# A change to a kernel

A Trainium2 kernel in raw Bass. Each change is traced through the code before it is run; then its result is given, and at the end why.

## The inputs

From the reference program:

~~~python
D_MODEL = 1024
BATCH = 1
SEQ = 256
DEPTH = 1
HEAD_DIM = 64
N_BRANCHES = 4
BRANCH_WIDTH = D_MODEL // 4
A_HEADS = BRANCH_WIDTH // HEAD_DIM
A_PATTERNS = ((128, 1), (512, 4), (2048, 16))
A_BLOCK = 128
B_HEADS = BRANCH_WIDTH // HEAD_DIM
B_LATENT = D_MODEL // 16
IDX_HEADS = 8
IDX_DIM = 32
TOPK_MAX = 256
TOPK_DIV = 4
Q_BLOCK = 128
C_HEADS = 4
C_KEY_DIM = 32
C_VAL_DIM = BRANCH_WIDTH // C_HEADS
C_GATE_RANK = 16
C_GATE_TAU = 16.0
C_CHUNK = 64
D_HEADS = 4
D_HEAD_SIZE = BRANCH_WIDTH // D_HEADS
D_DECAY_RANK = 16
D_ICLR_RANK = 16
D_GATE_RANK = 32
D_GN_EPS = 64e-5
D_IN_WIDTH = 3 * BRANCH_WIDTH + D_DECAY_RANK + D_ICLR_RANK + D_GATE_RANK
RPB_BUCKETS = 32
RPB_MAX_DIST = 2048
RPB_HEADS = A_HEADS + B_HEADS
MOE_GROUPS = 4
MOE_PER_GROUP = 8
MOE_EXPERTS = MOE_GROUPS * MOE_PER_GROUP
MOE_TOPK = 2
MOE_HIDDEN = 256
DN_ALPHA = (2 * DEPTH) ** 0.25
DN_BETA = (8 * DEPTH) ** -0.25
LN_EPS = 1e-5
IN_WIDTH = sum(w for _, w in IN_SPLITS)
DEPTH_2 = 2
GRID_W = 64
def setup_inputs(seed=0):
    out = dict(first_inputs(seed))
    for name, value in second_inputs(seed + 1).items():
        if name != "x":
            out[name + "_2"] = value
    return out
def setup_inputs(seed=0):
    import zlib
    import numpy as np
    out = dict(_drawn_inputs(seed))
    spreads = {}
    factors = {'b_kv_gain': 5.534,
     'c_a_up': 2.863,
     'c_norm_gain': 4.887,
     'd_w2': 4.626,
     'd_a0': 6.289,
     'd_k_k': 8.0,
     'd_k_a': 4.491,
     'd_gn_w': 6.473,
     'd_gn_b': 8.0,
     'ln_b': 3.063,
     'router_g_bias': 8.0,
     'router_e_bias': 7.97,
     'ctx_2': 5.646,
     'l0_q_gain_2': 8.0,
     'l0_k_gain_2': 8.0,
     'l0_rpb_2': 8.0,
     'l0_ln1_b_2': 2.796,
     'l0_conv_b_2': 8.0,
     'l0_ln2_b_2': 2.796,
     'l1_cq_gain_2': 8.0,
     'l1_ckv_gain_2': 8.0,
     'l1_w_uq_2': 5.625,
     'l1_ln1_b_2': 2.926,
     'l1_conv_b_2': 36.273,
     'l1_ln2_b_2': 2.868}
    for name, (base, spread) in spreads.items():
        noise = np.random.default_rng([zlib.crc32(name.encode()), seed]).standard_normal(out[name].shape)
        drawn = base * np.exp(spread * noise) if base else spread * noise
        out[name] = __import__('jax').numpy.asarray(drawn.astype(out[name].dtype))
    for name, factor in factors.items():
        out[name] = (out[name] * factor).astype(out[name].dtype)
    return out
~~~

## The kernel

This version passes the check below. Parts that the changes do not touch are left out, as marked.

~~~python
import math
from contextlib import ExitStack
import numpy as np
import concourse.bass as bass
from concourse import mybir
F32 = mybir.dt.float32
F32R = mybir.dt.float32r
I32 = mybir.dt.int32
ALU = mybir.AluOpType
ACT = mybir.ActivationFunctionType
AX = mybir.AxisListType
P = 128
D = 1024
KC = D // P
S = 256
NBANK = 8
RING = 6
SPLIT_RING = 3
BLOCKS = 8
TILE = BLOCKS * P
# ... lines 21 to 27 left out
EXPERTS = 32
SLOTS = 32
EXTRA = 2 * S // (SLOTS + 1)
MOE_BLOCKS = EXPERTS + EXTRA
# ... lines 32 to 104 left out
def early_stream():
    items, pair = [], 0
    for work in BESIDE.values():
        for w in work:
            if w[0] == "in":
                items += [("in", IN_BLOCKS.index(n)) for n in (w[1], IN_PAIRS.get(w[1])) if n]
            elif w[0] == "gate":
                items.append(("gate", 4 * w[1] + w[2]))
# ... lines 113 to 115 left out
    for m in range(KC + 1):
        if m < KC:
            items.append(("branch", m))
        if m:
            items.append(("out", m - 1))
    return items
def stream_plan():
    order = [("moe", 6 * (EXPERTS - 1))]
# ... lines 124 to 135 left out
def moe_blocks():
    order = [1, 0]
    for e in range(2, EXPERTS):
        order.append(e)
        if e % 2 == 0:
            order.append(EXPERTS + e // 2 - 1)
    assert len(order) == MOE_BLOCKS
    return order
def moe_stream():
    order, items = moe_blocks(), []
    for i, b in enumerate(order + [None]):
        if b is not None and 0 < b < EXPERTS:
            items += [(b, q) for q in range(4)]
# ... lines 149 to 163 stand in the diff
        out[name] = (at, n)
        at += n
# ... lines 166 to 173 stand in the diff
               ("bada0", 48), ("bada1", 48), ("q_gain", 1), ("k_gain", 1),
               ("l0ln1g", 8), ("l0ln1b", 8), ("l0ln2g", 8), ("l0ln2b", 8),
               ("l1ln1g", 8), ("l1ln1b", 8), ("l1ln2g", 8), ("l1ln2b", 8),
# ... lines 177 to 179 left out
CONST, NCONST = columns(CONST_ITEMS)
PARAM, NPARAM = columns(PARAM_ITEMS)
def build(nc, wall, consts, params, xin, ctxin, rpb_pad, out):
# ... lines 183 to 186 left out
    split_order += [first[st] + n for st in SPLIT for n in range(stage_tiles[st])]
    split_at = {t: i for i, t in enumerate(split_order)}
    whole_at = {t: i for i, t in enumerate(t for t in range(n_tiles) if t not in split_at)}
# ... lines 190 to 202 stand in the diff
        return t
    def split_until(t):
        if t >= moe0:
            return split_at[min(t + SPLIT_RING, run_end(t + 1)) - 1] + 1
        end = split_at[t]
        while end < split_at[t] + SPLIT_RING and split_order[end] < min(t + RING, moe0):
# ... lines 209 to 212 left out
    with ExitStack() as ctx:
# ... lines 214 to 218 left out
        def sem(name):
            if name not in sems:
                sems[name] = ctx.enter_context(nc.semaphore(name))
            return sems[name]
        ring = sb("ring", [P, RING, TILE])
        w_hi = sb("w_hi", [P, SPLIT_RING, TILE], F32R)
        w_lo = sb("w_lo", [P, SPLIT_RING, TILE], F32R)
        w_extra = nc.alloc_sbuf_tensor_at("w_extra", [P, 6, TILE], F32, offset=nc.sbuf_base - 4 * 2 * SPLIT_RING * TILE)
        con = sb("con", [P, NCONST])
        par = sb("par", [P, NPARAM])
        XC = sb("XC", [P, KC, 2 * S])
        XCR = nc.alloc_sbuf_tensor_at("XC_f32r", [P, KC, 2 * S], F32R, offset=nc.sbuf_base - 4 * KC * 2 * S)
        x_hi = XCR[:, :, S:2 * S]
        BIG = sb("BIG", [P, 3 * 4096])
        BIGR = as_f32r("BIG_f32r", 3 * 4096)
        lnst = sb("lnst", [P, 3, 512])
# ... lines 235 to 242 left out
        def c_(name):
            o, n = CONST[name]
            return con[:, o:o + n]
        def p_(name):
            o, n = PARAM[name]
            return par[:, o:o + n]
# ... lines 249 to 253 left out
            def take(self, *shape, region=None):
                n = int(np.prod(shape))
                a = (self.region if region is None else region)[:, self.at:self.at + n]
                self.at += n
                assert self.at <= self.size, (self.at, self.size)
                if len(shape) == 1:
                    return a
                names = "abcde"[:len(shape)]
                return a.rearrange(f"p ({' '.join(names)}) -> p {' '.join(names)}",
                                   **{k: v for k, v in zip(names[1:], shape[1:])})
        Z = BIG[:, 0:4096]
        SQ = BIG[:, 4096:8192]
        HB = BIG[:, 8192:12288]
        X1 = XC[:, :, 0:S]
# ... lines 268 to 287 left out
        dF = a1.take(7, S + 1)
        cond_st = Arena(AR, arena_n, arena_n - 32 * KC).take(KC, 32)
        ada_rows = Arena(AR, arena_n, arena_n - 32 * KC - 1024).take(2, 512)
        bA = Arena(BIG, 12288)
# ... lines 292 to 302 left out
        cC = Arena(BIG, 12288, c_at)
# ... lines 304 to 310 left out
        bD = Arena(BIG, 12288)
# ... lines 312 to 317 left out
        dU = Arena(BIG, 12288, bD.at)
# ... lines 319 to 332 left out
        def ln_bufs(which):
            n = LN_N[which]
            z = Z[:, 0:KC * n].rearrange("p (k t) -> p k t", k=KC)
            sq = (Z[:, 2048:4096] if which == "b" else SQ[:, 0:KC * n]).rearrange("p (k t) -> p k t", k=KC)
# ... lines 337 to 345 stand in the diff
        rt = aM.take(2, 12, 32)
        r_pos = aM.take(2, 2, 32)
        r_cnt = aM.take(6, 32)
        r_two = aM.take(4, 2)
        r_ov = aM.take(3, EXTRA, 32)
        r_few = aM.take(8, EXTRA)
        slot_of = aM.take(2, EXTRA)
        slot_gate = aM.take(2, EXTRA)
        f_starts = aM.take(MOE_BLOCKS)
        i_starts = aM.take(MOE_BLOCKS).bitcast(I32)
        i_experts = aM.take(EXTRA).bitcast(I32)
        i_needed = aM.take(EXTRA).bitcast(I32)
        sel = aM.take_f32r(2, 512)
        Xs = aM.take(KC, 2 * S + SLOTS)
        Xb = aM.take(2, KC, SLOTS)
        m_h = aM.take(P)
        m_sg = aM.take(2, SLOTS)
        m_hT = aM.take(2, 2, SLOTS)
# ... lines 364 to 369 stand in the diff
        def in_split(n):
            return [BIGR[:, o:o + KC * n].rearrange("p (k t) -> p k t", k=KC) for o in (8192, 4096)]
        a2 = Arena(AR, arena_n, 0, ARR)
# ... lines 373 to 411 left out
        y1_hi, y1_lo = [BIGR[:, o:o + 2048].rearrange("p (k t) -> p k t", k=KC) for o in (8192, 10240)]
        tq1 = SQ[:, 3072:4096].rearrange("p (a b) -> p a b", a=2)
        scr_t5 = nc.dram_tensor("t5_rows", [8, 16, 512], F32, kind="Internal").ap()
# ... lines 415 to 430 stand in the diff
        w_used = sem("split_tiles_used")
        def spec(q, k, v, bias=None, nk=S):
            return dict(q=q, k=k, v=v, bias=bias, nk=nk)
        att1, att2, att3 = [], [], []
        for br, (fq, fk, fv) in enumerate(((F["aq"], F["ak"], av), (F["bq"], None, vb))):
            for j in range(2):
                for i in range(2):
                    pair_ = []
                    for h in (2 * j, 2 * j + 1):
                        r = slice(64 * (h % 2), 64 * (h % 2) + 64)
                        k = fk[r, j, :] if br == 0 else F["ckv"][r, 0, :]
                        pair_.append(spec(fq[r, j, i * P:(i + 1) * P], k, [fv[:, t, h * 64:(h + 1) * 64] for t in range(2)],
                                          bias1[:, 4 * br + h, i, :]))
                    att1.append(pair_)
        for hp in range(8):
            for i in range(4):
                pair_ = []
                for h in (2 * hp, 2 * hp + 1):
# ... lines 449 to 453 left out
                    if i < 2:
                        b = na_bias[:, h - 8, i, :] if h >= 8 else None
                        pair_.append(spec(q[:, i * P:(i + 1) * P], kk, [V0[:, t, v0:v0 + 64] for t in range(4)], b, 512))
                    else:
                        pair_.append(spec(q[:, i * P:(i + 1) * P], kk[:, S:2 * S],
                                          [V0[:, t, v0:v0 + 64] for t in (2, 3)]))
                att2.append(pair_)
        for j in range(8):
            for i in range(2):
                att3.append([spec(None, None, [V1[:, t, h * 64:(h + 1) * 64] for t in range(4)], None, 512)
# ... lines 464 to 499 left out
        plan.append("ADA_BANKS")
# ... lines 501 to 538 left out
        plan.append("ALL_BANKS")
# ... lines 540 to 544 left out
        plan.append("EIGHT_BANKS")
        add(("mean", "a"), ("var", "a"), ("rs", "a"))
        add("rt", ("xt", 0, 0), "lg", *[("xt", t, half) for t in range(2) for half in range(2)][1:], "pos",
            *[("gx", k) for k in range(KC)])
        plan.append("MOE")
# ... lines 550 to 578 left out
        job, at, uses = {}, 0, [0] * NBANK
        moe_uses = None
        turn = NBANK
        for name in plan:
# ... lines 583 to 588 left out
            if name == "ALL_BANKS":
                turn = NBANK - 4
                for n in range(2 * ADA_GROUPS):
                    uses[ADA_BANK + n % 2] += 1
                    job[("ada", n)] = (ADA_BANK + n % 2, uses[ADA_BANK + n % 2])
                uses[MODS_BANK] += 1
                job["mods"] = (MODS_BANK, uses[MODS_BANK])
# ... lines 596 to 601 left out
            job[name] = (b, uses[b])
            at += 1
        def bank(eng, name):
            b, use = job[name]
            eng.wait_ge(bank_ready[b], use)
            return ps[b]
        def evacuated(eng, name):
            b, use = job[name]
            eng.wait_ge(bank_free[b], use)
        def frees(ins, name):
            ins.then_inc(bank_free[job[name][0]], 1)
# ... lines 613 to 616 left out
        def _(sp):
            for t in range(RING):
                if t == 1:
                    sp.wait_ge(x_landed[1], 16)
                sp.dma_start(ring[:, t, :], wall[t]).then_inc(w_ready[t], 16)
            t = RING
            stream = moe_stream()
            while t < n_tiles:
                old = t - RING
                place = split_at if old in split_at else whole_at
                freed = w_split if old in split_at else w_free
                end = min(run_end(old + 1) + RING, n_tiles)
                for edge in (moe0, moe1):
                    if t < edge:
                        end = min(end, edge)
                in_moe = moe0 <= t < moe1
                ahead = 6 if t >= moe1 else 0
                rounds = 0 if in_moe else (end - t) // RING
                if rounds > 1:
                    with sp.Fori(0, rounds) as r:
                        for q in range(RING):
                            sp.wait_ge(freed, r * RING + (place[old] + q + 1))
                            sp.dma_start(ring[:, (t + q) % RING, :], wall[r * RING + (t + ahead + q)])\
                                .then_inc(w_ready[(t + q) % RING], 16)
                    t += rounds * RING
                while t < end:
                    src = wall[t + ahead]
                    if in_moe:
                        b, q = stream[t - moe0]
                        src = wall[moe0 + 6 * b + q]
                        if t == moe0 + RING:
                            sp.wait_ge(w_used, last_split_use)
                            for part, (q, n) in enumerate(((0, 4), (4, 2))):
# ... lines 650 to 655 stand in the diff
                    elif before is not None:
                        sp.wait_ge(w_free, whole_at[before] + 1)
                    sp.dma_start(slot(t), src).then_inc(w_ready[slot_at[t]], 16)
# ... lines 659 to 666 stand in the diff
                diag = att1_diag if st == "att1" else att2_diag
                for p in range(len(att_pairs[st])):
                    gp_.wait_ge(sem("att_recip"), before_[st] // 2 + p + 1)
                    if p >= 2:
                        b, use = job[(st, "O", p - 2)]
                        gp_.wait_ge(bank_ready[b], use)
# ... lines 673 to 690 left out
            def z_total(which):
                z, _ = ln_bufs(which)
                acc = lnst[:, 2, 0:LN_N[which]]
# ... lines 694 to 707 left out
            def new_x(which):
                z, _ = ln_bufs(which)
# ... lines 710 to 729 left out
            for k in range(KC):
                evacuated(gp_, ("gx", k))
# ... lines 732 to 747 left out
        def _(pe):
            state = {"tile": None, "held": 1, "pending": None, "at": 0}
            def open_(name):
                b, use = job[name]
# ... lines 752 to 756 left out
                if use > 1:
                    pe.wait_ge(bank_free[b], use - 1)
                return ps[b]
            def mm(o, lhsT, rhs, start=True, stop=True, done=None, **kw):
                ins = nc.tensor.matmul(o, lhsT, rhs, start=start, stop=stop, **kw)
                note(ins, done)
            def note(ins, done):
                if done is not None:
                    ins.then_inc(bank_ready[job[done][0]], 1)
# ... lines 766 to 768 left out
            def release():
                if state["held"]:
                    free = w_used if state["tile"] in split_at else w_free
# ... lines 772 to 775 left out
                    state["pending"] = (free, state["held"] + more)
                    state["held"] = 0
            def tile(stage, n):
                t = place_of(stage, n)
                if t != state["tile"]:
# ... lines 781 to 787 left out
                    state["tile"], state["held"] = t, 1
# ... lines 789 to 801 left out
            def split_linear(name, stage, n0, nk, x, o, each=None):
                for k in range(nk):
# ... lines 804 to 808 left out
                    split_product(o, w, (n0 + k) % BLOCKS, x[0][:, k, :],
                                  x[1][k] if isinstance(x[1], list) else x[1][:, k, :], k == 0, k == nk - 1,
                                  bank_ready[job[name][0]] if k == nk - 1 else None)
# ... lines 812 to 815 left out
            def ada_pick():
# ... lines 817 to 820 left out
                for c in range(4):
                    o = b[:, 96 * l:96 * l + 96].rearrange("p (g h c s) -> p g h c s", g=ADA_GROUPS, h=2, c=4)
                    mm(o[:, g, :, c, :], ada_rows[:, n % 2, c * P:(c + 1) * P],
                       c_("pick").rearrange("p (h s) -> p h s", h=2),
                       done="mods" if n == 2 * ADA_GROUPS - 1 and c == 3 else None)
                ada["picked"] += 1
            def ada_pairs(count):
                for _ in range(count):
# ... lines 829 to 833 left out
                    b = ps[job[("ada", n)][0]]
# ... lines 835 to 844 left out
            def in_block(name):
# ... lines 846 to 851 left out
                for k in range(KC):
                    w = tile("in", n + k // 4)
                    cs = slice((k % 4) * S, (k % 4 + 1) * S)
                    for t in range(2):
                        ts = slice(t * P, (t + 1) * P)
                        split_sum(bs[t][:, 0:S], (x_hi[:, k, ts], x_lo[k][:, ts]), (w[0][:, cs], w[1][:, cs]),
                                  k == 0, k == KC - 1, bank_ready[job[("in", n + t)][0]] if k == KC - 1 else None)
            def gate_block(m, n):
                b = open_(("gt", m, n))
                w = tile("gate", 4 * m + n)
                for k in range(KC):
                    split_product(b[:, 0:S], w, k, x_hi[:, k, :], x_lo[k], k == 0, k == KC - 1,
                                  bank_ready[job[("gt", m, n)][0]] if k == KC - 1 else None)
# ... lines 865 to 873 left out
            def keys(j):
# ... lines 875 to 881 left out
                for k in range(2):
                    split_product(b, w, 4 * k + j % 4, ckv_hi[:, k, :], ckv_lo[:, k, :], k == 0, k == 1,
                                  bank_ready[job[("kT", j)][0]] if k else None)
                if j == 7:
                    release()
            def attention(st):
# ... lines 888 to 891 left out
                def key_scores(t, bs):
                    j, qs = t // 2, slice(t % 2 * P, (t % 2 + 1) * P)
                    both = []
                    for q in range(2):
# ... lines 896 to 899 left out
                        both.append([(qh, kl), (ql, kh), (qh, kh), (rh, kr_lo[rr, :]), (rl, kr_hi[rr, :]), (rh, kr_hi[rr, :])])
# ... lines 901 to 905 left out
                for t in range(n + 3):
# ... lines 907 to 935 left out
                    if 0 <= t - 2 < n:
                        b = open_((st, "O", t - 2))
                        pe.wait_ge(sem("att_diag"), before_[st] + 2 * (t - 1))
                        for q in range(2):
                            mm(b[64 * q:64 * q + 64, P:2 * P], c_("ones")[:, 0:64], diag[:, (2 * t - 4 + q) % 4, :],
# ... lines 941 to 947 left out
            def centre(which):
                n = LN_N[which]
                b = open_(("centre", which))
                pe.wait_ge(sem("z_added"), Z_ADDED[which] + 5)
# ... lines 952 to 958 stand in the diff
                z, sq = ln_bufs(which)
                release()
                if which in "ab":
                    b = open_(("mean", which))
                    for k in range(KC):
# ... lines 964 to 967 left out
                        mm(b[:, 0:n], c_("ones"), z[:, k, :], k == 0, k == KC - 1, ("mean", which) if k == KC - 1 else None)
                b = open_(("var", which))
                def squares(k):
                    pe.wait_ge(sem("var_in"), SQUARED[which] + k + 1)
                    for j in range(4):
                        mm(b[32 * j:32 * j + 32, 0:q], c_("ones")[:, 0:32], sq[:, k, j * q:(j + 1) * q], k == 0,
# ... lines 974 to 977 left out
                else:
                    late, delta = open_(("late", which)), open_(("delta", which))
                    def late_sum(k):
                        for j in range(4):
                            mm(late[32 * j:32 * j + 32, 0:q], c_("ones")[:, 0:32], z[:, k, j * q:(j + 1) * q],
                               k == KC - 2, k == KC - 1, ("late", which) if k == KC - 1 and j == 3 else None,
                               tile_position=(0, 32 * j))
                    def late_spread(k):
                        mm(delta[:, 0:n], c_("ones"), z[:, k, :], k == KC - 2, k == KC - 1,
# ... lines 987 to 1001 left out
                for j in range(4):
                    quarter = c_("heads_c")[:, 64 * j:64 * j + 64]
                    for half in range(2):
                        mm(b[64 * half:64 * half + 64, j * q:(j + 1) * q], quarter, lnst[:, 0, 0:q], True, True,
                           ("rs", which) if j == 3 and half else None, tile_position=(0, 64 * half))
            def split_pair(names, stage, n0, x, os, ready):
# ... lines 1008 to 1011 left out
                ws.append((w_hi[:, split_at[other] % SPLIT_RING, :], w_lo[:, split_at[other] % SPLIT_RING, :]))
                for k in range(KC):
                    pe.wait_ge(sem("h_split"), ready + k + 1)
                    for q in range(2):
                        split_product(os[q], ws[q], k, x[0][:, k, :], x[1][:, k, :], k == 0, k == KC - 1,
# ... lines 1017 to 1023 stand in the diff
                for m in range(2):
                    mm(b[:, m * S:(m + 1) * S], p_("lora")[r0:r0 + k, m * P:(m + 1) * P], small_act[r0:r0 + k, :],
                       done=name if m else None)
# ... lines 1027 to 1033 stand in the diff
                   done="iwt" if t else None, tile_position=(96, 0))
            beside("kk")
            b = open_("kkn")
# ... lines 1037 to 1072 left out
            for name, l, r_ in steps:
                if name in BESIDE:
                    beside(name)
                if name == "Z1":
# ... lines 1077 to 1080 left out
                    mm(b[0:8, :], p_("rpb_rows")[0:34, :], c_("buckets")[0:34, :], done="t5")
# ... lines 1082 to 1191 left out
            for m in range(KC + 1):
                if m < KC:
                    for half in range(2):
# ... lines 1195 to 1198 left out
                        for n in (2 * half, 2 * half + 1):
                            for k in range(2):
                                split_product(b[:, (n % 2) * S:(n % 2 + 1) * S], w, n * 2 + k, ys_hi[:, n, k, :],
                                              ys_lo[:, n, k, :], k == 0, k == 1,
                                              bank_ready[job[("br", m, half)][0]] if n % 2 and k == 1 else None)
                if m == 1:
                    out_banks = [open_(("out1", h)) for h in range(4)]
                if m:
# ... lines 1207 to 1209 left out
                    for o in range(KC):
                        split_product(out_banks[o // 2][:, (o % 2) * S:(o % 2 + 1) * S], w, o, mg_hi[:, k, :],
                                      mg_lo[:, k, :], k == 0 and o % 2 == 0, k == KC - 1 and o % 2 == 1,
                                      bank_ready[job[("out1", o // 2)][0]] if o % 2 and k == KC - 1 else None,
# ... lines 1214 to 1217 left out
            for k in range(KC):
                pe.wait_ge(sem("ln_out"), k + 1)
                mm(b[0:36, 0:S], router[:, k, :], X1[:, k, :], k == 0, k == KC - 1, "rt" if k == KC - 1 else None)
            def turned(t, half):
                b = open_(("xt", t, half))
                for c in range(4):
                    transpose(b[:, c * P:(c + 1) * P], X1[:, 4 * half + c, t * P:(t + 1) * P], ident,
# ... lines 1225 to 1228 left out
            for t in range(2):
                mm(b[:, 64 * t:64 * t + 36], lgT[0:36, t * P:(t + 1) * P], ident[0:36, 0:36], done="lg" if t else None)
# ... lines 1231 to 1236 left out
            mm(b[:, 0:32], later, picked(0))
            mm(b[:, 32:64], later, picked(1), True, False)
            mm(b[:, 32:64], c_("ones"), picked(0), False, True)
            mm(b[:, 64:96], c_("ones"), picked(0), True, False)
            mm(b[:, 64:96], c_("ones"), picked(1), False, True, "pos")
# ... lines 1242 to 1254 left out
            def moe_weights(n, q):
# ... lines 1256 to 1259 left out
                pe.wait_ge(extra_ready[q // 4], 16 * (b - EXPERTS + 2 if b else 1))
# ... lines 1261 to 1274 left out
            def moe_turn(n):
# ... lines 1276 to 1278 left out
                nc.tensor.transpose(ps[1][:, 0:P], m_h, ident).then_inc(sem("moe_tr"), 1)
# ... lines 1280 to 1436 left out
            for k in range(6):
                mm(b[:, 0:S], c_("ones"), cq_sq1[:, k, :], k == 0, k == 5, "cqms" if k == 5 else None)
# ... lines 1439 to 1465 left out
        def _(act):
            seq = [0]
            chain = sem("act_seq")
            def step(ins, name=None):
                if name is None:
                    seq[0] += 1
                    ins.then_inc(chain, 1)
                    act.wait_ge(chain, seq[0])
                else:
                    counts[name] = counts.get(name, 0) + 1
                    ins.then_inc(sem(name), 1)
                    act.wait_ge(sem(name), counts[name])
# ... lines 1478 to 1485 left out
            def feed_to(end):
                for i in range(fed[0], end):
# ... lines 1488 to 1491 left out
                    f(w_hi[:, i % SPLIT_RING, :], ring[:, t % RING, :], ACT.Copy).then_inc(w_high, 1)
                fed[0] = max(fed[0], end)
            ada_n = [0]
            def ada_out(count):
                for _ in range(count):
# ... lines 1497 to 1499 left out
            def attention(st, y_hi=None):
# ... lines 1501 to 1503 left out
                for t in range(n + 3):
# ... lines 1505 to 1514 left out
                    for q in range(2):
                        if 0 <= t - 1 < n:
                            nk, u = pairs[t - 1][q]["nk"], 2 * t - 2 + q
                            if t >= 3:
                                b, use = job[(st, "O", t - 3)]
                                act.wait_ge(bank_ready[b], use)
# ... lines 1521 to 1537 left out
            def layer_norm(which):
# ... lines 1539 to 1546 left out
                if which in "ab":
# ... lines 1548 to 1554 left out
                    frees(f(lnst[:, 0, 0:q], bank(act, ("var", which))[:, 0:q], ACT.Sqrt, bias=SV[:, EPS5:EPS5 + 1],
                            scale=1024 / D), ("var", which))
                else:
# ... lines 1558 to 1560 left out
                    frees(f(lnst[:, 1, 0:q], bank(act, ("late", which))[:, 0:q], ACT.Square, scale=D ** -0.5),
                          ("late", which))
                    evacuated(act, ("var", which))
                    tell(f(lnst[:, 0, 0:q], lnst[:, 0, 0:q], ACT.Sqrt, bias=SV[:, EPS6:EPS6 + 1]), "var_in")
# ... lines 1565 to 1568 left out
                if which not in LN_NEXT:
                    name = LN_GAIN[which]
                    for k in range(KC):
                        scaled(k)
                        tell(f(X1[:, k, :], z[:, k, :], ACT.Identity, bias=p_(name + "b")[:, k:k + 1],
# ... lines 1574 to 1577 left out
                hi, _ = in_split(512 if which == "b" else n)
                for k in range(KC + 1):
                    if k < KC:
# ... lines 1581 to 1583 left out
                        for t in range(n // S):
                            ts = slice(t * S, (t + 1) * S)
                            ins = f(lnst[:, k % 3, ts], z[:, k, ts], ACT.Identity, bias=MOD[:, l, 24 * part + k, t:t + 1],
                                    scale=SC1[:, l, part, k, t:t + 1])
                        tell(ins, "h_raw")
                    if k:
                        act.wait_ge(sem("h_raw"), done + k)
                        tell(f(hi[:, k - 1, 0:n], lnst[:, (k - 1) % 3, 0:n], ACT.Copy), "h_high")
            def context_high(k):
                if k >= 3:
                    act.wait_ge(sem("ctx_split"), k - 2)
                tell(f(lnst[:, k % 3, S:2 * S], XC[:, k, S:2 * S], ACT.Identity, bias=MOD[:, 0, k, 1:2],
                       scale=SC1[:, 0, 0, k, 1:2]), "ctx_raw")
                act.wait_ge(sem("ctx_raw"), k + 1)
                tell(f(in_split(512)[0][:, k, S:2 * S], lnst[:, k % 3, S:2 * S], ACT.Copy), "ctx_high")
            for j in range(4):
                act.dma_start(X1[:, 2 * j:2 * j + 2, :], xin[2 * j:2 * j + 2].rearrange("k p t -> p k t"))\
                    .then_inc(x_landed[j], 16)
            dst = {"ik": F["ik"][:, 0, :], "ckv": F["ckv"][:, 0, :], "cq": F["cq"][:, 0, :], "ck": F["ck"][:, 0, :],
                   "small": dF[:, 0, 1:]}
            for m in range(2):
                for nm in ("iq", "bq", "cg", "aq", "ak"):
                    dst[f"{nm}{m}"] = F[nm][:, m, :]
                for q, nm in enumerate(("dr", "dk", "dv")):
                    dst[f"{nm}{m}"] = dF[:, 1 + 2 * q + m, 1:]
# ... lines 1609 to 1618 left out
            def beside(point, near=None):
                for work_ in BESIDE[point]:
                    if work_[0] == "in":
                        in_unit(work_[1])
                    elif work_[0] == "gate":
                        _, m, n = work_
# ... lines 1625 to 1644 left out
            for k in range(KC):
                act.wait_ge(x_landed[k // 2], 16)
                tell(f(x_hi[:, k, :], X1[:, k, :], ACT.Copy), "x_in_high")
# ... lines 1648 to 1655 stand in the diff
            act.wait_ge(sem("d_shifted"), 1)
# ... lines 1657 to 1663 stand in the diff
                    ins = f(DZ[name[1]][:, m, :], b[:, m * S:(m + 1) * S], ACT.Sigmoid,
                            bias=p_("d_w0" if name == "dw" else "d_a0")[:, m:m + 1])
                    if m:
# ... lines 1667 to 1787 left out
            for k in range(0, KC, 2):
                frees(f(Xs[:, k, 0:512], bank(act, ("gx", k)), ACT.Copy), ("gx", k))
            held_until = [moe_order.index(0)] + [moe_order.index(EXPERTS + e) for e in range(EXTRA - 1)]
            extra_after = {n + 1: e for e, n in enumerate(held_until)}
            def load_extra(e):
# ... lines 1793 to 1795 left out
                expert = act.value_load(i_experts[0:1, e:e + 1], min_val=0, max_val=EXPERTS - 1)
                needed = act.value_load(i_needed[0:1, e:e + 1], min_val=0, max_val=1)
                for part, (q, n) in enumerate(((0, 4), (4, 2))):
                    src = wall[bass.ds(expert * 6 + (moe0 + q), n)].rearrange("k p c -> p k c")
                    act.dma_start(w_extra[:, q:q + n, :], src, cond=needed,
                                  bounds_check="skip_entire_dma").then_inc(extra_ready[part], 16)
            for n in range(MOE_BLOCKS):
                act.wait_ge(sem("moe_gu"), n + 1)
                f(m_h, ps[0][:, 0:P], ACT.Copy).then_inc(sem("moe_h"), 1)
                act.wait_ge(sem("moe_tr"), n + 1)
                f(m_sg, ps[1][:, 0:2 * SLOTS].rearrange("p (c s) -> p c s", c=2), ACT.Silu)\
                    .then_inc(sem("moe_silu"), 1)
                act.wait_ge(sem("moe_st"), n + 1)
                f(m_selT[:, n % 3, :], ps[3][:, 0:S], ACT.Copy).then_inc(sem("moe_selT"), 1)
# ... lines 1810 to 1815 stand in the diff
                    context_high(n - CTX_FROM)
            act.wait_ge(sem("moe_y"), MOE_BLOCKS)
            feed("l0in", 0)
# ... lines 1819 to 1844 left out
            def gated(name, l, n, stage=None, norm=None):
                for m in range(KC):
# ... lines 1847 to 1864 left out
                    ts = lnst[:, m % 2, 0:n]
# ... lines 1866 to 1902 left out
            for n in range(9):
# ... lines 1904 to 1919 left out
                if n == 4:
                    evacuated(act, "ckvms1")
                    tell(f(lnst[:, 1, :], lnst[:, 1, :], ACT.Sqrt), "latent_rms")
# ... lines 1923 to 1930 left out
            tell(f(lnst[:, 0, 0:S], lnst[:, 0, 0:S], ACT.Sqrt), "latent_rms")
# ... lines 1932 to 1964 left out
        def _(dve):
# ... lines 1966 to 1970 left out
            def low(i, t, r_need):
                dve.wait_ge(w_high, r_need)
                V.tensor_tensor(w_lo[:, i % SPLIT_RING, :], ring[:, t % RING, :],
# ... lines 1974 to 1982 left out
            def step(ins, name=None):
                if name is None:
                    seq[0] += 1
                    ins.then_inc(chain, 1)
                    dve.wait_ge(chain, seq[0])
                else:
                    counts[name] = counts.get(name, 0) + 1
                    ins.then_inc(sem(name), 1)
                    dve.wait_ge(sem(name), counts[name])
# ... lines 1992 to 2048 left out
            def layer_norm(which):
# ... lines 2050 to 2065 left out
                else:
                    b = bank(dve, ("var", which))
                    evacuated(dve, ("late", which))
                    frees(V.tensor_tensor(lnst[:, 0, 0:q], b[:, 0:q], lnst[:, 1, 0:q], ALU.subtract), ("var", which))
                    dve.wait_ge(sem("var_in"), SQUARED[which] + KC + 1)
                tell(V.reciprocal(lnst[:, 0, 0:q], lnst[:, 0, 0:q]), "ln_recip")
# ... lines 2072 to 2082 left out
                for k in range(KC + 2):
# ... lines 2084 to 2098 left out
                    if which in LN_NEXT and k >= 2:
# ... lines 2100 to 2102 left out
                        tell(rest(lo[:, k - 2, 0:n], lnst[:, (k - 2) % 3, 0:n], hi[:, k - 2, 0:n]), "h_split")
            def context_low(k):
                hi, lo = in_split(512)
                dve.wait_ge(sem("ctx_high"), k + 1)
# ... lines 2107 to 2113 stand in the diff
                tell(rest(x_lo[k], X1[:, k, :], x_hi[:, k, :]), "x_in_split")
                if k < 3:
                    feed_to(k + 1)
# ... lines 2117 to 2126 left out
            def shifted(q):
                evacuated(dve, ("in", q))
                step(V.tensor_tensor(dS[:, q, :], dF[:, q, 0:S], dF[:, q, 1:S + 1], ALU.subtract))
                step(V.scalar_tensor_tensor(dS[:, q, :], dS[:, q, :], p_("d_mu")[:, q:q + 1], dF[:, q, 1:S + 1],
                                            ALU.mult, ALU.add), "d_shifted")
            r_, k_, v_ = dS[:, 1:3, :], dS[:, 3:5, :], dS[:, 5:7, :]
# ... lines 2133 to 2146 stand in the diff
                for c in range(NCH):
                    cs = slice(c * CH, (c + 1) * CH)
                    ins = V.tensor_tensor_scan(DD["cum"][:, m, cs], c_("scan_ones"), DD["lw"][:, m, cs], 0.0,
# ... lines 2150 to 2183 left out
            masks = {"N": "upper", "A": "lower", "GRB": "upper_incl", "GAK": "upper", "GRK": "upper_incl"}
# ... lines 2185 to 2192 left out
            step(V.tensor_tensor(U["D"], U["N"], bc(c_("diag16"), 8), ALU.mult), "d_split")
            step(V.tensor_tensor(U["Dt"], U["A"], bc(c_("diag16"), 8), ALU.mult), "d_split")
            step(V.tensor_tensor(U["Lo"], U["N"], U["D"], ALU.subtract), "d_split")
            step(V.tensor_tensor(U["Z"], U["D"], bc(c_("eye64"), 8), ALU.add), "d_split")
            step(V.tensor_tensor(U["W"], U["Dt"], bc(c_("eye64"), 8), ALU.add), "d_split")
# ... lines 2198 to 2250 left out
            def index_scores(i):
# ... lines 2252 to 2265 left out
                step(V.scalar_tensor_tensor(work[:, i, 0, :], score[:, i, :], 8 ** -0.5,
                                            c_("causal")[:, i * S:(i + 1) * S], ALU.mult, ALU.add))
# ... lines 2268 to 2315 left out
            for c in range(NCH):
                cs = slice(c * CH, (c + 1) * CH)
                ins = V.tensor_tensor_scan(C["cum"][:, cs], c_("scan_ones"), C["la"][:, cs], 0.0, ALU.mult, ALU.add)
# ... lines 2319 to 2325 left out
            for h in range(4):
                b = bank(dve, ("catt", h))
                frees(V.tensor_tensor(c_att[:, h, :, :], b[:, 0:P].rearrange("p (a b) -> p a b", a=2),
                                      bc(c_("upper_incl"), 2), ALU.mult), ("catt", h))
            beside("c2")
            for c in range(3):
# ... lines 2332 to 2340 left out
                step(V.tensor_tensor(c_sm[:, c, :], c_state[:, c, :], c_("heads_c"), ALU.mult), "c_states")
# ... lines 2342 to 2378 left out
                    step(V.tensor_tensor(scale, scale, gain.unsqueeze(2).broadcast_to([P, KC, ns]), ALU.mult), "mods")
            z, _ = ln_bufs("a")
# ... lines 2381 to 2450 left out
            step(V.tensor_tensor_scan(upto, c_("scan_ones")[:, 0:32], cnt, 0.0, ALU.mult, ALU.add))
# ... lines 2452 to 2467 left out
            step(V.tensor_tensor_scan(more_upto, c_("scan_ones")[:, 0:32], more, 0.0, ALU.mult, ALU.add))
# ... lines 2469 to 2487 left out
                frees(V.tensor_copy(Xs[:, k, 0:512], bank(dve, ("gx", k))), ("gx", k))
# ... lines 2489 to 2521 left out
            for n in range(MOE_BLOCKS + 1):
# ... lines 2523 to 2527 left out
                if n:
                    dve.wait_ge(sem("moe_y"), n)
                    V.tensor_copy(m_y, ps[2][:, 0:S]).then_inc(sem("moe_y_out"), 1)
# ... lines 2531 to 2534 left out
                if n == CTX_FROM + 1:
                    dve.wait_ge(w_free, whole_at[last_in_far] + 1)
# ... lines 2537 to 2541 left out
                    tell(V.tensor_tensor(na_bias[:, n - 16, :, :], na_bias[:, n - 16, :, :], bc(c_("na_mask"), 2), ALU.add),
                         "na_masked")
# ... lines 2544 to 2573 left out
            def centring(which, first_part):
                n = LN_N[which]
                z, _ = ln_bufs(which)
# ... lines 2577 to 2588 left out
            def residual(name, n, normed, stage=None, norm=None):
                zz, _ = ln_bufs("c" if n == 512 else "e")
# ... lines 2591 to 2670 left out
            step(V.tensor_tensor(kr1[:, 0:S], kr1[:, 0:S], c_("cosm"), ALU.mult))
# ... lines 2672 to 2703 left out
                    step(V.tensor_tensor(qq, qq, bc(c_("cosm"), 2), ALU.mult))
# ... lines 2705 to 2717 left out
def shape_constants():
# ... lines 2719 to 2741 left out
    put("cosm", np.tile(co, (4, 1)))
# ... lines 2743 to 2751 left out
    count = ok * ((dist <= 128) * 1 + (dist % 4 == 0) + (dist % 16 == 0))
# ... lines 2753 to 2758 left out
    put("na_mask", np.tile(np.where(inside, 0.0, NEG), (2, 4)))
    i, j = np.arange(64)[:, None], np.arange(64)[None, :]
    put("upper", np.tile(i < j, (2, 1)))
    put("upper_incl", np.tile(i <= j, (2, 1)))
    put("lower", np.tile(i > j, (2, 1)))
    put("diag16", np.tile(i // 16 == j // 16, (2, 1)))
    put("eye64", np.tile(i == j, (2, 1)))
# ... lines 2766 to 2769 left out
    pick = np.zeros((P, 2, 2))
# ... lines 2771 to 2776 left out
def lay_out(v):
    f32 = np.float32
    def blocks(w, order="mk"):
        kk, mm = w.shape
# ... lines 2781 to 2839 left out
    par = np.zeros((P, NPARAM), f32)
# ... lines 2841 to 2901 left out
~~~

## The check

Each version is built for the chip and then run in the instruction-level simulator with its race detector on. The run must end, and the outputs must be finite and agree with the reference within bounds. A version can fail by a data race, a semaphore race, a deadlock, NaN or inf, wrong values, a read of memory that it has not written, or a refusal by the build. The simulator fills memory that was never written with NaN and refuses most reads of bytes that still belong to an earlier tile.

## Change 1, to the kernel above

~~~diff
--- before.py
+++ after.py
@@ -149,15 +149,22 @@
         if i and 0 < order[i - 1] < EXPERTS:
             items += [(order[i - 1], 4), (order[i - 1], 5)]
     return items
-FAR = 8
-def moe_slot(i, moe0):
-    if i < 140:
-        j = i % (RING + FAR)
-        return (moe0 + j) % RING if j < RING else j
-    if i < 170:
-        j = (i - 140) % (RING + FAR // 2)
-        return (moe0 + 170 + j) % RING if j < RING else j
-    return (moe0 + i) % RING
+FAR_ROUTED, FAR_LOW, FAR_SPARE, FAR_TURNED = 4, 4, 4, 4
+FAR = FAR_ROUTED + FAR_LOW + FAR_SPARE + FAR_TURNED
+CTX_TILE = 140
+FIRST_USES = [(f"x_quarter_{j}_then_spare_slot_{j}_in", 16) for j in range(FAR_SPARE)] \
+    + [("params_then_turned_slot_0_in", 16), ("consts_then_turned_slot_1_in", 16), ("weights_in_turned_slot2", 0),
+       ("turned_slot_3_in_then_stored", 0)]
+def moe_slots(moe0):
+    held = {(moe0 + j) % RING: j for j in range(RING)}
+    held |= {RING + j: RING + j for j in range(FAR)}
+    to_the_end = [q for q in held if q < RING + FAR_ROUTED or RING + FAR_ROUTED + FAR_LOW < q < RING + FAR - FAR_TURNED]
+    slots = []
+    for i in range(6 * (EXPERTS - 1)):
+        q = min(to_the_end if i >= CTX_TILE else held, key=lambda q: held[q])
+        held[q] = RING + FAR + i
+        slots.append(q)
+    return slots
 def columns(items):
     at, out = 0, {}
     for name, n in items:
@@ -166,8 +173,8 @@
     return out, at
 CONST_ITEMS = [("ident", 128), ("ones", 128), ("blockones", 128), ("rot", 128),
                ("cos64", 256), ("sin64", 256), ("cosm", 256), ("sinm", 256), ("buckets", 512),
-               ("na_mask", 256), ("upper", 64), ("upper_incl", 64), ("lower", 64), ("diag16", 64), ("eye64", 64),
-               ("heads_c", 256), ("causal", 512), ("scan_ones", 64), ("pick", 4)]
+               ("causal", 512), ("na_mask", 256), ("upper", 64), ("upper_incl", 64), ("lower", 64), ("diag16", 64), ("eye64", 64),
+               ("heads_c", 256), ("scan_ones", 64), ("pick", 4)]
 PARAM_ITEMS = [("kv_gain", 1), ("c_a_bias", 1), ("c_norm_gain", 2), ("d_mu", 7), ("d_w0", 2), ("d_a0", 2),
                ("d_k_k", 2), ("d_k_a", 2), ("d_r_k", 2), ("d_gn_w", 2), ("d_gn_b", 2),
                ("ln1g", 8), ("ln2g", 8), ("ln1b", 8), ("ln2b", 8),
@@ -190,13 +197,14 @@
     moe0 = first["moe"]
     moe1 = moe0 + stage_tiles["moe"]
     slot_at, earlier, landed, held_by, times = {}, {}, {}, {}, [0] * (RING + FAR)
+    in_moe_slot = moe_slots(moe0)
     for t in range(n_tiles):
-        q = moe_slot(t - moe0, moe0) if moe0 <= t < moe1 else t % RING
+        q = in_moe_slot[t - moe0] if moe0 <= t < moe1 else t % RING
         slot_at[t], earlier[t] = q, held_by.get(q)
         held_by[q] = t
         times[q] += 1
-        landed[t] = 16 * times[q]
-    last_in_far = max(t for t in range(moe0, moe1) if slot_at[t] >= RING + FAR // 2)
+        landed[t] = 16 * times[q] + (FIRST_USES[q - RING - FAR_ROUTED - FAR_LOW][1] if q >= RING + FAR_ROUTED + FAR_LOW else 0)
+    last_in_far = moe0 + CTX_TILE - 1
     def run_end(t):
         while t < n_tiles and (t in split_at) == ((t - 1) in split_at or t == 0):
             t += 1
@@ -337,9 +345,6 @@
             return z, sq
         aM = Arena(AR, arena_n, 0, ARR)
         iota = aM.take(512)
-        ones_row = aM.take(512)
-        later = aM.take(P)
-        lgT = aM.take(S)
         lg_g = aM.take(2, 4)
         lg_e = aM.take(2, 32)
         rev = aM.take(32)
@@ -364,6 +369,9 @@
         m_y = aM.take(S)
         m_sel = aM.take(2, 2, 4 * SLOTS)
         m_selT = aM.take(3, S)
+        ones_row, later, lgT = m_selT[:, 0:2, :].rearrange("p a b -> p (a b)"), m_h, m_y
+        spare_tiles = [aM.take(TILE) for _ in range(2)] + [con[:, CONST["buckets"][0]:CONST["buckets"][0] + TILE],
+                                                           lnst[:, 0:2, :].rearrange("p a b -> p (a b)")]
         assert aM.at <= arena_n - 4160
         xt_hi = BIGR[:, 8192:10240].rearrange("p (t d) -> p t d", t=2)
         xt_lo = BIGR[:, 10240:12288].rearrange("p (t d) -> p t d", t=2)
@@ -415,16 +423,25 @@
         scr_na = nc.dram_tensor("na_rows", [8, CH, 896], F32, kind="Internal").ap()
         bank_ready = [sem(f"bank_ready{b}") for b in range(NBANK)]
         bank_free = [sem(f"bank_free{b}") for b in range(NBANK)]
-        w_ready = [sem(f"weights_in_slot{s}") for s in range(RING)] + [sem(f"weights_in_far_slot{s}") for s in range(FAR)]
+        w_ready = [sem(f"weights_in_slot{s}") for s in range(RING)] + [sem(f"weights_in_far_slot{s}") for s in range(FAR_ROUTED + FAR_LOW)] \
+            + [sem(name) for name, _ in FIRST_USES]
         def slot(t):
             q = slot_at[t]
-            return ring[:, q, :] if q < RING else BIG[:, (q - RING) * TILE:(q - RING + 1) * TILE]
+            if q < RING:
+                return ring[:, q, :]
+            q -= RING
+            if FAR_ROUTED + FAR_LOW <= q < FAR - FAR_TURNED:
+                return spare_tiles[q - FAR_ROUTED - FAR_LOW]
+            if q >= FAR - FAR_TURNED:
+                q -= FAR_SPARE
+            return BIG[:, q * TILE:(q + 1) * TILE]
         def landed_in(eng, t):
             eng.wait_ge(w_ready[slot_at[t]], landed[t])
+        stored = w_ready[RING + FAR - 1]
         extra_ready = [sem("extra_up_weights"), sem("extra_down_weights")]
         moe_order = moe_blocks()
         last_split_use = split_at[early["out", KC - 1]] + 1
-        x_landed = [sem(f"x_quarter_{j}_in") for j in range(4)]
+        x_landed = [sem(f"x_quarter_{j}_then_spare_slot_{j}_in") for j in range(4)]
         w_free = sem("ring_slots_freed")
         w_high = sem("weight_high_parts")
         w_split = sem("weight_tiles_split")
@@ -650,6 +667,10 @@
                                 sp.dma_start(w_extra[:, q:q + n, :], wall[moe0 + q:moe0 + q + n].rearrange("k p c -> p k c"))\
                                     .then_inc(extra_ready[part], 16)
                             sp.wait_ge(sem("ln_out"), KC)
+                        if t == moe0 + RING + FAR - FAR_TURNED:
+                            for k in range(KC):
+                                b, use = job[("gx", k)]
+                                sp.wait_ge(bank_ready[b], use)
                     before = earlier[t]
                     if before is not None and before in split_at:
                         sp.wait_ge(w_split, split_at[before] + 1)
@@ -659,8 +680,8 @@
                     t += 1
             for k in range(KC):
                 sp.wait_ge(sem("ln_out"), KC + k + 1)
-                sp.dma_start(out[k], X1[:, k, :]).then_inc(sem("stored"), 16)
-            sp.wait_ge(sem("stored"), 16 * KC)
+                sp.dma_start(out[k], X1[:, k, :]).then_inc(stored, 16)
+            sp.wait_ge(stored, 16 * (in_moe_slot.count(RING + FAR - 1) + KC))
         @block.gpsimd
         def _(gp_):
             def diagonals(st):
@@ -952,7 +973,7 @@
                 mm(b[:, 0:n], c_("ones"), lnst[:, 2, 0:n], done=("centre", which))
             def idle_products(o, count):
                 for _ in range(count):
-                    mm(o[:, 0:S], c_("ones"), c_("causal")[:, 0:S])
+                    mm(o[:, 0:S], c_("ones"), c_("cosm"))
             def norm_sums(which):
                 n = LN_N[which]
                 q = n // 4
@@ -1017,7 +1038,7 @@
                                       bank_ready[job[names[q]][0]] if k == KC - 1 else None)
                 state["tile"], state["held"] = other, 2
             beside("lora")
-            pe.wait_ge(sem("params_in"), 16)
+            pe.wait_ge(sem("params_then_turned_slot_0_in"), 16)
             pe.wait_ge(sem("small_act"), 4)
             for name, r0, k in (("dw", R_W, 16), ("da", R_A, 16), ("dg", R_G, 32)):
                 b = open_(name)
@@ -1027,7 +1048,7 @@
             b = open_("ca")
             mm(b[:, 0:S], p_("lora")[R_C:R_C + 16, 0:P], small_act[R_C:R_C + 16, :], done="ca",
                tile_position=(96, 0))
-            pe.wait_ge(sem("consts_in"), 16)
+            pe.wait_ge(sem("consts_then_turned_slot_1_in"), 16)
             b = open_("iwt")
             for t in range(2):
                 mm(b[:, 32 * t:32 * t + 32], small_act[R_C:P, t * P:(t + 1) * P], ident[R_C:P, R_C:P],
@@ -1648,8 +1669,8 @@
                 if k < 3:
                     feed_to(k + 1)
             act.wait_ge(w_ready[3], 16)
-            act.dma_start(par[:, :], params).then_inc(sem("params_in"), 16)
-            act.dma_start(con[:, :], consts).then_inc(sem("consts_in"), 16)
+            act.dma_start(par[:, :], params).then_inc(sem("params_then_turned_slot_0_in"), 16)
+            act.dma_start(con[:, :], consts).then_inc(sem("consts_then_turned_slot_1_in"), 16)
             in_unit("small")
             in_unit("dr0")
             in_unit("dr1")
@@ -1657,7 +1678,7 @@
             for r0, fn in ((R_W, ACT.Tanh), (R_A, ACT.Copy), (R_G, ACT.Sigmoid), (R_C, ACT.Copy)):
                 tell(f(small_act[r0:r0 + 32, :], dS[r0:r0 + 32, 0, :], fn), "small_act")
             in_unit("dk0")
-            act.wait_ge(sem("params_in"), 16)
+            act.wait_ge(sem("params_then_turned_slot_0_in"), 16)
             for name in ("dw", "da"):
                 b = bank(act, name)
                 for m in range(2):
@@ -1810,6 +1831,7 @@
                 if n in extra_after:
                     load_extra(extra_after[n])
                 if n == CTX_FROM:
+                    act.wait_ge(w_free, whole_at[last_in_far] + 1)
                     act.wait_ge(sem("ctx_in"), 16)
                     act.wait_ge(sem("mods"), 4)
                 if CTX_FROM <= n < CTX_FROM + KC:
@@ -2107,7 +2129,7 @@
                 tell(rest(lo[:, k, S:2 * S], lnst[:, k % 3, S:2 * S], hi[:, k, S:2 * S]), "ctx_split")
             V.memset(SV[:, EPS5:EPS5 + 1], 1024 * 1e-5)
             V.memset(SV[:, EPS6:EPS6 + 1], 1024 * 1e-6)
-            step(V.memset(dF[:, :, 0:1], 0.0), "d_pad")
+            step(V.memset(dF[:, :, 0:1], 0.0))
             step(V.memset(cond_st[:, :, :], 0.0), "cond_zero")
             for k in range(KC):
                 dve.wait_ge(sem("x_in_high"), k + 1)
@@ -2133,14 +2155,14 @@
             feed_in("small")
             feed_in("dr0")
             feed_in("dr1")
-            dve.wait_ge(sem("params_in"), 16)
+            dve.wait_ge(sem("params_then_turned_slot_0_in"), 16)
             shifted(0)
             feed_in("dk0")
             shifted(1)
             shifted(2)
             feed_in("dk1")
             shifted(3)
-            dve.wait_ge(sem("consts_in"), 16)
+            dve.wait_ge(sem("consts_then_turned_slot_1_in"), 16)
             evacuated(dve, "dw")
             step(V.tensor_scalar(DD["lw"], DZ["w"], -W_DECAY, None, ALU.mult))
             for m in range(2):
~~~

### Trace

1. The hunks in order.
 - `FAR` goes from 8 to 16; `moe_slot` becomes `moe_slots`, with groups routed (slots 6-9), low (10-13), spare (14-17) and turned (18-21), plus `FIRST_USES`.
 - `CONST_ITEMS`: `causal` moves directly behind `buckets`.
 - `landed` adds 16 for re-used semaphores; `last_in_far = moe0 + 139`.
 - Arena: `ones_row`, `later`, `lgT` become views of `m_selT`, `m_h`, `m_y`; `spare_tiles` are two arena tiles, `con` from `buckets`, and `lnst[:, 0:2, :]`.
 - `slot(t)`, `w_ready`, `stored` and `x_landed` use the new names.
 - SP waits for the `gx` banks at tile `moe0 + 18`; the final store wait changes.
 - `idle_products` uses `cosm`.
 - Params and consts semaphores are renamed; ACT gains a `w_free` wait at `CTX_FROM`; `d_pad` becomes a chained step.

2. Slot assignment by hand. `held` starts with the six ring slots as 0..5, then slots 6..21. `min` picks the oldest, so tiles 0..139 go round 22 positions: tile 17 to slot 17, tile 18 to slot 18, tile 22 to the first ring slot. At i = 140, 140 mod 22 = 8. Positions 8..21 hold tiles 118..131, positions 0..7 hold 132..139. From 140 on only `to_the_end` counts: `q < 10` or `14 < q < 18`. That is slots 0-9 and 15, 16, 17: thirteen slots. Slot 14, an arena tile, drops out.

3. Tiles from 140: slot 8 (118 is oldest), slot 9 (119), slot 15 (125), slot 16 (126), slot 17 (127). So tile 144 goes to slot 17, and with thirteen slots in rotation 157, 170 and 183 follow it there. Slot 17 gives `q - RING = 11`, so `spare_tiles[3]`, which is `lnst[:, 0:2, :]`. Question: is `lnst` idle for the rest of the MoE?

4. It is not. For n from `CTX_FROM` to `CTX_FROM + 7`, ACT calls `context_high(n - CTX_FROM)`, whose first write is `f(lnst[:, k % 3, S:2 * S], XC[:, k, S:2 * S], ...)`. For k = 0, 1, 3, 4, 6, 7 that lies in rows 0 and 1, columns 256:512, the second half of each 512-column row of the weight tile in slot 17. `context_low` on DVE reads the same bytes, since it takes `lnst[:, k % 3, S:2 * S]`.

5. Is there an ordering that saves it? The new ACT wait is `act.wait_ge(w_free, whole_at[last_in_far] + 1)`, the use of tile 139. It covers tile 127, the last tile in slot 17 before 140, but not tile 144. SP's load of tile 144 waits only `w_free >= whole_at[before] + 1` with `before` = 127. Nothing in that wait concerns ACT or `ctx_split`. So the load may be issued before ACT reaches `CTX_FROM`, and PE must still read it afterwards.

6. Can the block positions keep the two apart? In `moe_blocks` an even expert e stands at 3e/2 - 1: expert 24 at index 35. In `moe_stream` expert 24 has tiles 136..139 for q 0..3. Then come 140, 141 (expert 23's last two), 142, 143 (expert 24's last two), and expert 25 from 144 at index 37. Tile 157 is expert 27 q1 (index 40), 170 expert 29 q2 (index 43), 183 expert 31 q3 (index 46). The loop has 47 blocks, and eight context chunks inside it require `CTX_FROM <= 39`; the first also follows the use of tile 139. The writes therefore fall among these four residences, whichever start the omitted lines define. SP reloads slot 17 as soon as its previous tile is freed, so there is no empty interval tied to ACT. PE's progress through `moe_h` constrains individual blocks, not the DMA of a tile for a block that PE has not yet reached against a context write. The Trainium skill says engines run independently and unsynchronised access to the same memory is a hazard; here SP's DMA write, PE's read and ACT's write meet without a semaphore.

7. The other context buffers: `hi` is at BIG 8192..12287, the turned slots. They are absent from `to_the_end`, their last tile is 131, and the new ACT wait for 139 covers it. `lo` is at 4096..8191, the low slots, also absent; DVE's existing wait covers them. Both close. The wait protects `hi`, but not `lnst`.

8. Turned slots at the start: `xt_hi` and `xt_lo` are at BIGR 8192..12287. Slot 18 is first loaded by tile 18, exactly where SP waits `bank_ready` for all eight `gx` banks, the matmuls that read them. This closes.

9. Constants: `buckets` 512 plus `causal` 512 make 1024 = `TILE`, so `na_mask`, read later in the MoE, is beyond slot 16. `idle_products` now reads `cosm`, 256 columns = S, outside that tile. Closed.

10. Aliases: `later` in `m_h` is read by the pos matmuls on PE; ACT's `m_h` write waits `moe_gu`, issued later by PE. The Trainium skill states that matmuls complete in program order, so this closes. `m_y` is written after `moe_y`, and `m_selT` after `moe_st`. `ones_row` has its readers left out. Whether the arena holds 2048 more columns less 896 cannot be formed from the printed lines.

11. Semaphores: slots 14-19 start with one earlier DMA of 16, and `landed` adds 16; slots 20 and 21 add 0. The tile-14 load follows SP's `ln_out` wait at tile `moe0 + 6`, long after the 16-waits on x, params and consts. The final wait is 16 times (tiles in slot 21 + 8), matching its increments. `d_pad` remains DVE-local in the printed lines.

12. Ranking: the slot-17 reuse of `lnst` after tile 139 is present on every schedule as an unordered pair. Wrong expert weights or context values would follow, but the race detector meets the overlapping accesses first. Arena space and the earlier ACT wait cannot be decided from the print. The forecast is a data race on `lnst`.

Verdict before the run: it fails with a data race (chance of passing: 6 in 100).

### Result

The version failed with a data race.

~~~text
RaceCondition: Single-core race (core 0)
WRITE(lnst) without proper synchronization with prior op WRITE(lnst) that updates x_quarter_3_then_spare_slot_3_in to 144, but this WRITE only waited on x_quarter_3_then_spare_slot_3_in >= 128. The prior op is SDMA packets on HWDGE queue of SP (qSPDynamicHW) engines 0,1,2,3,4,5,6,7,8,9,10,11,12,13,14,15 (#328 on engine 0).
Prior Instruction I-767 :  SP DMACopy wait:S[ring_slots_freed]>=241 out=[dt.float32@lnst_set:[[1536, 128], [1, 1024]]] in=[dt.float32@wall_set+43515904:[[1024, 128], [1, 1024]]] queue=qSPDynamicHW mode=Copy oob_is_err=True cce_op=AluOpType.bypass single_packet=False ant_dge_precooked=True  update:S[x_quarter_3_then_spare_slot_3_in]+=16
Current Instruction I-17288 : ACT Activation wait:S[mods]>=4 out=[dt.float32@lnst_set+256:[[1536, 128], [1, 256]]] in=[dt.float32@XC_set+256:[[4096, 128], [1, 256]], dt.float32@MOD_set+1:[[192, 128], [1, 1]], dt.float32@SC1_set+1:[[64, 128], [1, 1]], 0] func=ActivationFunctionType.Identity  update:S[ctx_raw]++1
~~~

## Trying a fix

Steps 3 to 6 found this fault. I-767 is SP's load into slot 17, `spare_tiles[3]`, raising `x_quarter_3_then_spare_slot_3_in` to 144; I-17288 is the `context_high` write at `lnst` column 256. `lnst` must be slot 14, which `to_the_end` drops.

~~~diff
--- before.py
+++ after.py
@@ -371,6 +371,6 @@
         m_selT = aM.take(3, S)
         ones_row, later, lgT = m_selT[:, 0:2, :].rearrange("p a b -> p (a b)"), m_h, m_y
-        spare_tiles = [aM.take(TILE) for _ in range(2)] + [con[:, CONST["buckets"][0]:CONST["buckets"][0] + TILE],
-                                                           lnst[:, 0:2, :].rearrange("p a b -> p (a b)")]
+        spare_tiles = [lnst[:, 0:2, :].rearrange("p a b -> p (a b)")] + [aM.take(TILE) for _ in range(2)] \
+            + [con[:, CONST["buckets"][0]:CONST["buckets"][0] + TILE]]
         assert aM.at <= arena_n - 4160
         xt_hi = BIGR[:, 8192:10240].rearrange("p (t d) -> p t d", t=2)
~~~

With `lnst` in slot 14 its last tile is 124, whose use the ACT wait for tile 139 covers before `context_high`. Slot numbers, landing counts and arena size stay as they were. The first arena tile now serves to the end, so a left-out writer of it during the late MoE is a new risk. The load of tile 14 still follows `ln_out`. A second race hidden behind the first also remains possible, but passing is likely. Chance of passing: 84 in 100.

The patched version passed the check.

The run confirms that the race on `lnst` is gone and that no second fault stops the check; the patched version was not run on a chip. The patch cures: `lnst` now takes no tile after 124. No wait is added, and thirteen slots stay in rotation. "`lnst` must be slot 14" is too strong: lowering the upper bound in `to_the_end` by one would also exclude slot 17, leaving twelve slots.

## Why change 1 failed

The rule comes from `act.wait_ge(w_free, whole_at[last_in_far] + 1)`: it covers tiles up to 139, so a slot whose bytes the context work uses must take no later tile unless something else orders that tile's load and use against the context work. In the kernel before the change no weight slot lay in `lnst`.

A chip would be exposed to the same hazard: DMA and ACT write the same bytes, so PE may read context values as weights, or the context split may read weights.

The trace in hindsight. The forecast was right. Steps 2 and 3 decided it and hold, and so does the finding of step 5 about the waits: the slots kept after tile 139 include 17, and the wait on tile 139 cannot cover its later tiles. Step 5 worked the example on tile 144, whose landing (128) the message shows as already waited for. Its claim that PE must still read tile 144 after ACT reaches `CTX_FROM` is therefore not borne out: ACT's waits on PE's progress through the blocks can order that tile before the context write, but they do not order the load of tile 157. The reported load is the next one, tile 157, listed in step 6. `CTX_FROM` was left out, and step 6 bounded it without needing its value. The arena sum left open in step 10 and the earlier ACT wait in step 12 are settled for the check: the patched version keeps both and passed. The run also gives no sign of a second fault.

To carry over. When a scratch buffer is lent as a weight slot, list every tile the slot allocator puts there and check that the last one is no later than the tile whose release the buffer's next user waits for, directly or through another engine, or that another wait orders the two. Check a slot-range filter's ends against the list of lent buffers.
